# A change to a kernel

A Trainium2 kernel in raw Bass. Each change is traced through the code before it is run; then its result is given, and at the end why.

## The inputs

From the reference program:

~~~python
D_MODEL = 1024
BATCH = 1
SEQ = 2048
DEPTH = 1
MLA_HEADS = 8
MLA_Q_RANK = 256
MLA_KV_RANK = 128
MLA_NOPE_DIM = 64
MLA_ROPE_DIM = 32
MLA_QK_DIM = MLA_NOPE_DIM + MLA_ROPE_DIM
MLA_V_DIM = 64
MLA_WIDTH = MLA_HEADS * MLA_V_DIM
DSA_HEADS = 8
DSA_KV_HEADS = 2
DSA_HEAD_DIM = 64
DSA_WIDTH = DSA_HEADS * DSA_HEAD_DIM
DSA_ROT_DIM = DSA_HEAD_DIM // 4
IDX_HEADS = 8
IDX_DIM = 32
IDX_ROT_DIM = IDX_DIM // 4
INDEX_TOPK_MAX = 256
ROPE_THETA = 500000.0
Q_BLOCK = 128
NORM_EPS = 1e-6
IN_SPLITS = (
    MLA_Q_RANK, MLA_KV_RANK, MLA_ROPE_DIM, MLA_WIDTH,
    DSA_HEADS * DSA_HEAD_DIM, DSA_KV_HEADS * DSA_HEAD_DIM,
    DSA_KV_HEADS * DSA_HEAD_DIM, DSA_WIDTH,
    IDX_HEADS * IDX_DIM, IDX_DIM, IDX_HEADS,
    D_MODEL, D_MODEL,
)
D_IN = sum(IN_SPLITS)
N_MIXERS = 4
EPS = 1e-6
NEG = -1e30
BIG = 1e30
T5_BUCKETS = 32
T5_MAX_DIST = 128
ATTN_HEADS = 16
HEAD_DIM = D_MODEL // ATTN_HEADS
KV_HEADS = 4
GQA = ATTN_HEADS // KV_HEADS
SWA_WINDOW = 128
RWKV_HEAD = 64
def setup_inputs(seed=0):
    out = dict(first_inputs(seed))
    for name, value in second_inputs(seed + 1).items():
        if name != "x":
            out[name + "_2"] = value
    return out
def setup_inputs(seed=0):
    import zlib
    import numpy as np
    out = dict(_drawn_inputs(seed))
    spreads = {}
    factors = {'norm_gain': 8.0,
     'b_merge': 8.0,
     'mla_q_norm': 8.0,
     'mla_kv_norm': 8.0,
     'mla_q_gain': 8.0,
     'mla_k_gain': 8.0,
     'dsa_q_gain': 8.0,
     'dsa_k_gain': 8.0,
     'norm_g_2': 5.798,
     'a_sinks_2': 64.0}
    for name, (base, spread) in spreads.items():
        noise = np.random.default_rng([zlib.crc32(name.encode()), seed]).standard_normal(out[name].shape)
        drawn = base * np.exp(spread * noise) if base else spread * noise
        out[name] = __import__('jax').numpy.asarray(drawn.astype(out[name].dtype))
    for name, factor in factors.items():
        out[name] = (out[name] * factor).astype(out[name].dtype)
    return out
~~~

## The kernel

This version passes the check below. Parts that the changes do not touch are left out, as marked.

~~~python
import math
from contextlib import ExitStack
import numpy as np
import concourse.bass as bass
from concourse import mybir
from concourse.alu_op_type import AluOpType as ALU
F32 = mybir.dt.float32
F32R = mybir.dt.float32r
BF16 = mybir.dt.bfloat16
I32 = mybir.dt.int32
ACT = mybir.ActivationFunctionType
AX = mybir.AxisListType
P = 128
T = 2048
# ... lines 15 to 17 left out
GT = 512
NG = T // GT
EPS = 1e-6
H = 8
QK, NOPE, ROPE_M = 96, 64, 32
# ... lines 23 to 32 left out
WH, WKV, WG = 16, 4, 4
# ... lines 34 to 36 left out
class Sems:
    def __init__(self, nc):
        self.nc, self.live = nc, []
    def __call__(self, name, count=None):
        if count is None:
            self.live.append(self.nc.alloc_semaphore(name=name))
            return self.live[-1]
        return [self(f"{name}{i}") for i in range(count)]
    def end_stage(self):
        self.nc.clear_and_free_semaphores(self.live)
        self.nc.all_engine_barrier()
        self.live = []
# ... lines 49 to 91 left out
def stage_front(nc, sem, ident, a, h_dram, qkT, qbT, kbT, qiT, kiT, va, vb, wi, bias, mla):
# ... lines 93 to 95 left out
    place = lambda t, b: 6 * t + BLOCKS.index(b)
    S = 4
    stores_of = lambda z: 96 if BLOCKS[z % 6] == 5 else 32
    stored_until = lambda z: sum(stores_of(y) for y in range(z % S, z, S))
    with ExitStack() as c:
# ... lines 101 to 159 left out
        t_stored = sem("b_t_stored", S)
# ... lines 161 to 167 left out
        def free(eng, use):
            eng.wait_ge(released[ring[use] % 3], ring[use] // 3 + 1)
        def is_turned(eng, use):
            eng.wait_ge(turned, ring[use] + 1)
# ... lines 172 to 184 left out
        def _(sp):
# ... lines 186 to 230 left out
            for n in range(n_slots + 1):
                i, s = divmod(n, 12)
                if n == 12 * NT + 1:
                    sp.wait_ge(projected, 3 * NT)
                    for z in range(6 * 4 - S, 6 * 4):
                        sp.wait_ge(t_stored[z % S], stored_until(z) + stores_of(z))
# ... lines 237 to 247 left out
            for z in range(6 * NT - S, 6 * NT):
                sp.wait_ge(t_stored[z % S], stored_until(z) + stores_of(z))
            sp.wait_ge(v_stored, 32 * NT)
        @block.scalar
        def _(act):
# ... lines 253 to 294 left out
            def turn(use):
# ... lines 296 to 313 left out
                else:
                    z = place(t, j)
                    if z >= S:
                        act.wait_ge(t_stored[z % S], stored_until(z))
# ... lines 318 to 399 left out
        def _(dve):
# ... lines 401 to 410 left out
            def turn(use):
# ... lines 412 to 426 left out
                else:
                    z = place(t, j)
                    dve.wait_ge(t_hi, z + 1)
                    for r0, x0, x1 in turned_parts(j):
                        last = nc.vector.tensor_tensor(tl[0:r0, z % S, x0:x1], src[0:r0, x0:x1],
                                                       th[0:r0, z % S, x0:x1].bitcast(F32), ALU.subtract)
                    last.then_inc(done, 1)
            def evacuate(t, x):
                p = p_p[:, (3 * t + x) % 2]
                if x == 0:
                    dve.wait_ge(c_squared, 2 * t + 2)
                    for y, n in enumerate((256, 128)):
# ... lines 439 to 468 left out
            def norms(t):
# ... lines 470 to 476 left out
                if t == NT - 1:
                    dve.wait_ge(const_in, 16 * 5)
                    dve.drain()
                    for n, (h0, h1) in enumerate(((0, H), (H, H + KV))):
# ... lines 481 to 488 left out
            for n, (rd, f0) in enumerate(FREQS):
# ... lines 490 to 540 left out
        def _(pool):
# ... lines 542 to 579 left out
            def store_h(t):
                for half in range(2):
                    free(pool, ("X", t, half))
# ... lines 583 to 585 left out
            def spread_k(t):
                pool.wait_ge(c_kept, t + 1)
                if t >= 2:
                    is_turned(pool, ("B", t - 2, 3))
# ... lines 590 to 600 left out
            def gains(t):
# ... lines 602 to 608 left out
                for n, (h0, h1) in enumerate(((0, H), (H, H + KV)) if t < NT - 1 else ()):
# ... lines 610 to 635 left out
        def _(pe):
            def turn(use):
                kind, t, j = use
                r = ring[use]
                if kind == "X":
                    pe.wait_ge(x_normed, t + 1)
                    blocks = [(P, xt[:, t % 2, (4 * j + x) * P:(4 * j + x + 1) * P]) for x in range(4)]
                elif kind == "C":
                    pe.wait_ge(c_kept, t + 1)
                    blocks = [(P, cc[:, x * P:(x + 1) * P]) for x in range(3)]
                elif j < 4:
                    pe.wait_ge(roped, t + 1)
                    blocks = [(P, qk[:, t % 2, QK * (4 * j + x):QK * (4 * j + x) + P]) for x in range(4)]
                else:
# ... lines 650 to 652 left out
                    blocks = [(P, x[:, y * P:(y + 1) * P]) for y in range(4)] if j == 4 else [
# ... lines 654 to 656 left out
                for x, (r0, src) in enumerate(blocks):
                    last = nc.tensor.transpose(p_t[0:r0, r % 3, x * P:(x + 1) * P], src, ident[:])
                last.then_inc(turned, 1)
            def project(t, x, part):
                use, w = 3 * t + x, PARTS[x][1]
                if part == 0:
                    if x == 0:
                        free(pe, ("X", t, 0))
                        free(pe, ("X", t, 1))
                    if use >= 2:
                        read = use - 2
                        if read % 3 == 0:
                            pe.wait_ge(c_squared, 2 * (read // 3) + 2)
                        elif read % 3 == 1:
                            pe.wait_ge(v_lo, 3 * (read // 3) + 1)
                        else:
                            pe.wait_ge(p_kept, 2 * (read // 3) + 2)
# ... lines 674 to 680 left out
            def up_project(t, u):
                use = 4 * t + u
                if u == 0:
                    free(pe, ("C", t, 0))
# ... lines 685 to 688 left out
                if use >= 3:
                    tile, read = divmod(use - 3, 4)
                    if read < 2:
                        pe.wait_ge(q_up, 4 * tile + read + 1)
                    else:
                        pe.wait_ge(v_lo, 3 * tile + read)
# ... lines 695 to 709 left out
                if i < NT:
                    project(i, s // 4, s % 4)
                if n == 9:
                    bias.tensor(pe)
                if front_up(n) is not None:
                    up_project(*front_up(n))
                if front_turn(n) is not None:
                    turn(front_turn(n))
# ... lines 718 to 730 stand in the diff
    def act_start(self, act): ...
# ... lines 732 to 813 stand in the diff
    n_halved = [sum(halved(m) for m in range(n)) for n in range(len(units) + 1)]
    piece = {step[1:4]: x for x, step in enumerate(step for step in steps if step[0] == "S")}
    last_piece = lambda n, s: -(-units[n]["keys"][s] // GT) - 1
    n_b = [sum(len(u["blocks"]) for u in units[:n]) for n in range(len(units) + 1)]
    A = layer.score_banks
    B = 6 - A
    ring = lambda n, place: (n_b[n] + n + place) % B
# ... lines 821 to 827 stand in the diff
        tl = sb("tl", [P, S, GT], F32R)
        sums = sb("sums", [P, R, 2, 4])
        inv = sb("inv", [P, 2, 4])
        spread = sb("spread", [P, 2, GT])
        halves = sb("halves", [P, 2, GT])
        lower = sb("lower", [HD, GT])
        ot = sb("ot", [HD, 2, GT])
        p_s = c.enter_context(nc.psum_tensor(f"{tag}_p_s", [P, A, GT], F32))
        p_t = c.enter_context(nc.psum_tensor(f"{tag}_p_t", [P, B, GT], F32))
        p_o = c.enter_context(nc.psum_tensor(f"{tag}_p_o", [P, 2, GT], F32))
        scored, moved, shifted, exped, turned, hi_done, lo_done, multiplied, inverted, inv_turned, spread_done, weighed, out_done = (
            sem(f"{tag}_{n}") for n in ("scored", "moved", "shifted", "exped", "turned", "hi_done",
                                        "lo_done", "multiplied", "inverted", "inv_turned", "spread_done",
                                        "weighed", "out_done"))
        stored, lowered, totaled = sem(f"{tag}_stored", 2), sem(f"{tag}_lowered"), sem(f"{tag}_totaled")
        n_s = [sum(-(-k // GT) for u in units[:n] for k in u["keys"]) for n in range(len(units) + 1)]
        output_read = weighed if layer.packed else out_done
        layer.setup(nc, sem, space, dict(exped=exped, inverted=inverted, multiplied=multiplied, moved=moved,
# ... lines 846 to 853 stand in the diff
            for n in range(ahead):
                layer.load(sp, n)
            for n in range(len(units)):
                if n + ahead < len(units):
                    layer.load(sp, n + ahead)
                if n >= 1:
                    sp.wait_ge(out_done, n)
                    sp.dma_start(layer.store(n - 1), ot[:, (n - 1) % 2]).then_inc(stored[(n - 1) % 2], 16)
                layer.sync_unit(sp, n)
            n = len(units) - 1
            sp.wait_ge(out_done, n + 1)
            sp.dma_start(layer.store(n), ot[:, n % 2]).then_inc(stored[n % 2], 16)
            for p in range(2):
                sp.wait_ge(stored[p], 16 * len(range(p, len(units), 2)))
            layer.sync_end(sp)
        @block.tensor
        def _(pe):
            layer.pe_start(pe)
            i = 0
            behind = []
            def multiply():
                n, place, j, s0 = behind.pop(0)
                b = n_b[n] + place
                if place == 0:
                    layer.wait_values(pe, n)
# ... lines 879 to 881 left out
                out = p_o[:, n % 2, s0 * P:GT]
                v, last = layer.values(n, j), place == len(units[n]["blocks"]) - 1
                hi, lo = th[:, b % S, s0 * P:GT], tl[:, b % S, s0 * P:GT]
                if layer.packed:
# ... lines 886 to 894 left out
            def wait_bank(n, place):
                r = n_b[n] + n + place - B
                if r < 0:
                    return
                m = max(x for x in range(n + 1) if n_b[x] + x <= r)
                if r - n_b[m] - m == len(units[m]["blocks"]):
# ... lines 901 to 903 left out
            for step in steps:
                if step[0] == "S":
                    _, n, s, ch, k0, w, last = step
                    if s == 0 and ch == 0:
                        layer.wait_scores(pe, n)
                    if i >= A:
                        pe.wait_ge(moved, i - A + 1)
                    layer.scores(p_s[:, i % A, 0:w], n, s, k0, w).then_inc(scored, 1)
                    i += 1
                elif step[0] == "B":
                    _, n, place, j, s0 = step
# ... lines 915 to 917 left out
                    for s in range(s0, 4):
                        last = nc.tensor.transpose(p_t[:, ring(n, place), s * P:(s + 1) * P],
                                                   probs(n, s, j * P, P), ident[:])
                    last.then_inc(turned, 1)
                    behind.append((n, place, j, s0))
                    if len(behind) > layer.lag:
                        multiply()
                elif step[0] == "V":
                    n = step[1]
                    place = len(units[n]["blocks"])
# ... lines 928 to 933 left out
            while behind:
                multiply()
        @block.vector
        def _(dve):
            layer.dve_start(dve)
            i = 0
            for step in steps:
                if step[0] == "S":
# ... lines 942 to 950 stand in the diff
                    if ch >= 2:
                        dve.wait_ge(moved, piece[n, s, ch - 2] + 1)
                        so_far = maxes[:, n % R, s, ch - 2:ch - 1]
                    dve.wait_ge(scored, i + 1)
                    nc.vector.tensor_tensor_reduce(
                        out=probs(n, s, k0, w), in0=p_s[:, i % A, 0:w],
                        in1=layer.bias(n, s, k0, w), scale=1.0, scalar=so_far,
                        op0=ALU.add, op1=ALU.max, accum_out=maxes[:, n % R, s, ch:ch + 1]).then_inc(moved, 1)
                    i += 1
                elif step[0] == "B":
                    _, n, place, j, s0 = step
                    b = n_b[n] + place
                    if b >= S:
                        dve.wait_ge(multiplied, b - S + 1)
                    dve.wait_ge(hi_done, b + 1)
                    nc.vector.tensor_tensor(tl[:, b % S, s0 * P:GT], p_t[:, ring(n, place), s0 * P:GT],
                                            th[:, b % S, s0 * P:GT].bitcast(F32),
                                            ALU.subtract).then_inc(lo_done, 1)
                    if place == 0:
# ... lines 970 to 975 left out
                        nc.vector.reciprocal(inv[:, n % 2], sums[:, n % R, 0]).then_inc(inverted, 1)
                elif step[0] == "O":
                    n = step[1]
                    dve.wait_ge(multiplied, n_b[n + 1])
                    dve.wait_ge(spread_done, n + 1)
                    if not layer.packed:
# ... lines 982 to 991 left out
        def _(act):
            layer.act_start(act)
            for step in steps:
                if step[0] == "E":
                    _, n, s, e = step
                    k0, w = exp_pieces(units[n], s, layer.exp_width)[e]
                    act.wait_ge(shifted, n_sub(n, s) + 1)
                    if n >= R and s == 0:
                        act.wait_ge(inverted, n - R + 1)
                    nc.scalar.activation(probs(n, s, k0, w), probs(n, s, k0, w), ACT.Exp, bias=shift[:, n % R, s:s + 1],
                                         scale=layer.scale, accum_out=sums[:, n % R, e, s:s + 1]).then_inc(exped, 1)
                elif step[0] == "B":
                    _, n, place, j, s0 = step
                    b = n_b[n] + place
                    act.wait_ge(turned, b + 1)
                    if b >= S:
                        act.wait_ge(multiplied, b - S + 1)
                    nc.scalar.activation(th[:, b % S, s0 * P:GT], p_t[:, ring(n, place), s0 * P:GT],
                                         ACT.Copy).then_inc(hi_done, 1)
                elif step[0] == "V":
# ... lines 1012 to 1015 left out
                    nc.scalar.activation(spread[:, n % 2], p_t[:, ring(n, len(units[n]["blocks"]))],
                                         ACT.Copy).then_inc(spread_done, 1)
        @block.gpsimd
        def _(pool):
            layer.pool_start(pool)
            n_shifted = n_totaled = 0
            for step in steps:
                if step[0] == "S" and step[6]:
                    _, n, s, ch = step[:4]
                    n_shifted += 1
                    m = maxes[:, n % R, s, ch:ch + 1]
                    pool.wait_ge(moved, piece[n, s, ch] + 1)
                    if n >= R:
                        pool.wait_ge(exped, n_exp[n - R, s])
                    if ch:
                        nc.gpsimd.tensor_scalar(shift[:, n % R, s:s + 1], m, maxes[:, n % R, s, ch - 1:ch],
                                                -layer.scale, ALU.max, ALU.mult).then_inc(shifted, 1)
                    else:
                        nc.gpsimd.tensor_scalar(shift[:, n % R, s:s + 1], m, -layer.scale, None,
                                                ALU.mult).then_inc(shifted, 1)
                elif step[0] == "B" and step[2] == 0 and halved(step[1]):
# ... lines 1037 to 1039 left out
                    nc.gpsimd.tensor_tensor(sums[:, n % R, 0], sums[:, n % R, 0], sums[:, n % R, 1],
                                            ALU.add).then_inc(totaled, 1)
                elif step[0] == "O" and layer.packed:
# ... lines 1043 to 1055 left out
class Mla(Attention):
    scale = QK ** -0.5
    tag = "mla"
    def __init__(self, nc, qkT, va, oT, bias_job, at, lo_odd):
        self.nc, self.qkT, self.va, self.oT, self.bias_job, self.at = nc, qkT, va, oT, bias_job, at
        self.of = [(h, NG - 1 - g if h % 2 else g) for h in range(H) for g in range(NG)]
        self.units = [dict(keys=[P * (NG * g + s + 1) for s in range(4)],
                           blocks=[(j, max(0, j - 4 * g)) for j in range(4 * g + 4)])
                      for _, g in self.of]
        pairs = {("hi", 0): at, ("hi", 1): at + 7 * H_HALF // 4, ("lo", 0): at + H_HALF, ("lo", 1): lo_odd}
        self.q, self.k = ([[nc.alloc_sbuf_tensor_at(f"mla_{x}_{half}{p}", [QK, T], F32R,
                                                    offset=pairs[half, p] + H_HALF // 8 * z) for p in range(2)]
                           for half in ("hi", "lo")] for z, x in enumerate("qk"))
# ... lines 1069 to 1075 stand in the diff
        self.sems = sems
        self.none = sb("none", [P, GT])
        self.causal = sb("causal", [P, GT])
        self.in_ = sem("mla_in", 2)
        self.bias_made = sem("mla_bias_made")
        self.bias_job.start_spread(sem)
    def pool_start(self, pool):
        g = self.nc.gpsimd
# ... lines 1084 to 1091 left out
    def sync_unit(self, sp, n):
        if n % NG == 2 and n // NG < self.bias_job.pieces:
# ... lines 1094 to 1096 left out
        if n == NG * (H - 1):
            sp.wait_ge(self.sems["multiplied"], self.sems["n_b"][n])
# ... lines 1099 to 1104 left out
    def load_unit(self, sp, n):
        h, g = n // NG, n % NG
        p = h % 2
        if h == 0:
            at, blocks = slice(g * GT, (g + 1) * GT), slice(4 * g, 4 * g + 4)
            done = self.first_in[g]
        elif g == 0:
            at, blocks, done = slice(0, T), slice(0, NT), self.in_[p]
        else:
            return
        if h >= 2 and g == 0:
            sp.wait_ge(self.sems["multiplied"], self.sems["n_b"][NG * (h - 1)])
# ... lines 1117 to 1119 left out
        sp.dma_start(self.v[:, p, blocks].bitcast(F32),
# ... lines 1121 to 1128 left out
    def scores(self, out, n, s, k0, w):
        p, t = n // NG % 2, self.of[n][1] * 4 + s
        q = [x[p][:, t * P:(t + 1) * P] for x in self.q]
        k = [x[p][:, k0:k0 + w] for x in self.k]
        return mm3(self.nc.tensor, out, q, k, start=True, stop=True)
    def bias(self, n, s, k0, w):
        if k0 + w == self.units[n]["keys"][s]:
# ... lines 1136 to 1146 left out
def gate_chunks():
    return [(c0 + P * j, row + P * j, func, j if biased else None)
            for c0, row, func, count, biased in ((C_GA, 0, ACT.Silu, 4, False), (C_GB, 512, ACT.Silu, 4, False),
                                                 (C_MA, 1024, ACT.Sigmoid, 16, True))
            for j in range(count)]
H_HALF = NT * KD * P * 4
PAIRED = 2
def gate_order():
    first = [(n, g) for g in range(NG) for n in range(PAIRED)]
    return first + [(n, g) for n in range(PAIRED, len(gate_chunks())) for g in range(NG)]
def index_steps(tiles, chunks):
    order = gate_order()
    total = len(order) * KD
    keys = lambda t: P * (t + 1)
    after_top = lambda t: 8 + int(5 * keys(t) / T)
    selection = lambda t: 4 + 6.5e-3 * keys(t)
    GATE = 0.68
    cost = [8.5e-3 * keys(tiles[0])] + [8.5e-3 * (keys(t) + keys(b)) + 7 for b, t in zip(tiles, tiles[1:])] + [
        8.5e-3 * keys(tiles[-1]) + 16]
    steps, given = [("W", 0), ("W", 1)], 0
    def give(count):
        nonlocal given
        for _ in range(min(count, total - given)):
            u, k = divmod(given, KD)
            steps.append(("G", u, k))
            given += 1
            chunk, g = order[u]
            if k == KD - 1:
                if (chunk, g) == (0, NG - 1):
                    steps.append(("W", 2))
                elif (chunk, g) == (2, 1):
                    steps.append(("W", 3))
                elif g == 0 and 3 <= chunk < len(gate_chunks()) - 1:
                    steps.append(("W", chunk + 1))
    passed = 0
    for n, t in enumerate(tiles + [None]):
        before, after = tiles[n - 1] if n else None, tiles[n - 2] if n >= 2 else None
        passed += cost[n]
        share = int((total - 4) * passed / sum(cost) + 0.5) - given
        marks = []
        if t is not None:
            heads = [("I", t, h, k0, width) for h in range(H) for k0, width in chunks(t)]
            begin = 0.6 * min(0.5, selection(after) / (share * GATE)) if after is not None else 0
            marks += [(begin + (1 - begin) * (x + 0.5) / len(heads), 1, step) for x, step in enumerate(heads)]
        if before is not None:
            marks += [((i + 0.5) / HALVINGS * 0.95, 0, ("H", before, i)) for i in range(HALVINGS)]
        if after is not None:
            marks.append((after_top(after) / share, 2, ("R", after)))
        done = 0
        for place, _, step in sorted(marks):
            give(int(place * share) - done)
            done = int(place * share)
            steps.append(step)
        give(share - done)
        if t is not None:
            steps.append(("M", t))
        if before is not None:
            steps.append(("T", before))
    give(total)
    steps.append(("R", tiles[-1]))
    return steps
def index_tiles():
    return list(range(NT - 1, TOPK // P - 1, -1))
class IndexInputs:
    def __init__(self, nc, space, at, qiT, kiT, wi, h_dram, w_in, b_merge):
        self.nc, self.qiT, self.kiT, self.wi, self.h_dram, self.w_in, self.b_merge = (
            nc, qiT, kiT, wi, h_dram, w_in, b_merge)
        self.hT = [nc.alloc_sbuf_tensor_at(f"i_hT_{n}", [P, NT, KD, P], F32R, offset=at + H_HALF * x)
                   for x, n in enumerate(("hi", "lo"))]
        sb = lambda n, s, d=F32: space(f"i_{n}", s, d)
        self.q = sb("q", [P, 2, H, P], F32R)
        self.k = sb("k", [P, T], F32R)
# ... lines 1219 to 1237 left out
    def load_w(self, sp, n):
        c0 = gate_chunks()[n][0]
        sp.dma_start(self.ws[:], self.w_in[:, c0:c0 + P].rearrange("(k p) n -> p k n", p=P))\
# ... lines 1241 to 1256 left out
def stage_index(nc, sem, ident, given, space, mask, gates, after):
    with ExitStack() as c:
        sb = lambda n, s, d=F32: space(f"i_{n}", s, d)
# ... lines 1260 to 1263 left out
        last_ob = nc.alloc_sbuf_tensor_at("i_last_ob", [P, GT], F32, offset=space.ranges[0][0] - 4 * GT)
        ob = sb("ob", [P, 2, GT])
        relu = sb("relu", [P, 3, WIDE])
        score = sb("score", [P, 2, T + 8])
        above = sb("above", [P, T], BF16)
        bias = sb("bias", [P, T], BF16)
# ... lines 1270 to 1292 left out
        consts, scored, relued, summed, masked, started, signed, stepped, counted, turned, made, fixed = (
            sem(f"i_{n}") for n in ("consts", "scored", "relued", "summed", "masked", "started", "signed",
                                    "stepped", "counted", "turned", "made", "fixed"))
        block = c.enter_context(nc.Block())
        def chunks(t):
            keys = P * (t + 1)
            return [(k0, min(WIDE, keys - k0)) for k0 in range(0, keys, WIDE)]
        tiles = index_tiles()
        place = {t: x for x, t in enumerate(tiles)}
        steps = index_steps(tiles, chunks)
# ... lines 1303 to 1311 left out
        def _(sp):
# ... lines 1313 to 1317 left out
            for u, (n, g) in enumerate(order):
# ... lines 1319 to 1332 left out
        def _(pe):
            pe.wait_ge(k_in, 80)
            n = 0
            for step in steps:
                if step[0] == "I":
                    _, t, h, k0, width = step
                    x = place[t]
                    if h == 0 and k0 == 0:
# ... lines 1341 to 1343 left out
                    for y in range(0, width, GT):
                        z = min(GT, width - y)
                        last = nc.tensor.matmul(p_s[:, n % 2, y:y + z], q[:, x % 2, h],
                                                k[:, k0 + y:k0 + y + z], start=True, stop=True)
                    last.then_inc(scored, 1)
                    n += 1
                elif step[0] == "R":
                    pe.wait_ge(counted, place[step[1]] + 1)
                    nc.tensor.transpose(p_l[0:1, 0:P], left[:], ident[:]).then_inc(turned, 1)
# ... lines 1353 to 1366 left out
        def _(act):
            act.wait_ge(bias_in, 16)
            n = 0
            for step in steps:
                if step[0] == "I":
                    width = step[4]
# ... lines 1373 to 1375 left out
                    nc.scalar.activation(relu[:, n % 3, 0:width], p_s[:, n % 2, 0:width],
# ... lines 1377 to 1406 left out
        def _(pool):
# ... lines 1408 to 1443 left out
            for x, t in enumerate(tiles):
# ... lines 1445 to 1455 left out
        def _(dve):
# ... lines 1457 to 1461 left out
            for step in steps:
# ... lines 1463 to 1468 left out
                if step[0] in ("G", "H", "R"):
# ... lines 1470 to 1473 left out
                if step[0] == "I":
                    _, _, h, k0, width = step
                    dve.wait_ge(relued, n + 1)
                    r, acc = relu[:, n % 3, 0:width], score[:, x % 2, k0:k0 + width]
# ... lines 1478 to 1498 left out
                elif step[0] == "T":
# ... lines 1500 to 1517 left out
                    dve.wait_ge(turned, x + 1)
# ... lines 1519 to 1536 left out
                        nc.vector.tensor_tensor(best[:], best[:], taken[:], ALU.mult)
                        nc.vector.tensor_scalar(gone[:], taken[:], 1.0, -SENTINEL, ALU.subtract, ALU.mult)
                        dve.drain()
                        nc.vector.tensor_tensor(best[:], best[:], gone[:], ALU.add)
                        dve.drain()
                        nc.vector.match_replace(out=whole, in_to_replace=best[:], in_values=whole, imm_value=NEG)
                        dve.drain()
                    nc.vector.tensor_scalar(bias[:, 0:keys], s, NEG / 2, NEG, ALU.is_ge,
                                            ALU.mult).then_inc(made, 1)
# ... lines 1546 to 1552 stand in the diff
        self.q = early("dsa_q", [P, 2, H, P], F32R)
        self.m = early("dsa_mask", [P, 2, T], BF16)
        self.k_lo = late("dsa_k_lo", [P, KV, T], F32R)
        self.v = late("dsa_v", [P, NT, KV, P], F32R)
        self.q_in, self.m_in, self.kv_in = ([nc.alloc_semaphore(name=f"dsa_{n}{x}") for x in range(count)]
                                            for n, count in (("q_in", 2), ("m_in", 2), ("kv_in", 2)))
        self.units = [dict(keys=[P * (t + 1)] * 4, blocks=[(j, 0) for j in range(t + 1)])
                      for t in range(NT) for g in range(KV)]
    def setup(self, nc, sem, space, sems):
        self.sems = sems
    pieces = (slice(0, GT), slice(GT, T))
# ... lines 1564 to 1568 left out
    def load_late(self, sp):
        for x, at in enumerate(self.pieces):
# ... lines 1571 to 1573 left out
    def load_keys(self, sp, x, dst, half):
        at = self.pieces[x]
# ... lines 1576 to 1587 left out
        at, keys = slice(t * P, (t + 1) * P), P * (t + 1)
# ... lines 1589 to 1607 left out
    def scores(self, out, n, s, k0, w):
        t, g = n // KV, n % KV
        q = self.q[:, t % 2, 4 * g + s]
        self.nc.tensor.matmul(out, q, self.k_hi[:, g, k0:k0 + w], start=True, stop=False)
        return self.nc.tensor.matmul(out, q, self.k_lo[:, g, k0:k0 + w], start=False, stop=True)
    def bias(self, n, s, k0, w):
        return self.m[:, n // KV % 2, k0:k0 + w]
# ... lines 1615 to 1630 left out
class BiasJob:
    pieces = 4
# ... lines 1633 to 1657 left out
    def store(self, sp, piece):
        n = P // self.pieces
        sp.dma_start(self.spread[:, piece * n:(piece + 1) * n],
                     self.row[:].unsqueeze(1).broadcast_to([WH, n, 3 * P])).then_inc(self.stored, 16)
    def finish(self, sp):
        sp.wait_ge(self.stored, 16 * self.pieces)
BAND_SCALE = HD ** -0.5
UNITS = NT * WKV
CHUNKS = 3
# ... lines 1667 to 1684 left out
class FinalInputs:
    def __init__(self, nc, at, band, w_z, hT, oT):
        self.w_z, self.hT, self.oT, self.gain = w_z, hT, oT, band.gain
        self.zh, self.zl = (nc.alloc_sbuf_tensor_at(f"f_z{half}", [P, KD, D], F32R, offset=at + 2 * BAND_W * x)
                            for x, half in enumerate("hl"))
        self.hs = nc.alloc_sbuf_tensor_at("f_hs", [P, 2, 2, KD, 2 * P], F32R, offset=at + 4 * BAND_W)
        self.x = nc.alloc_sbuf_tensor_at("f_x", [P, 2, D], F32, offset=at + 6 * BAND_W)
        self.a = nc.alloc_sbuf_tensor_at("f_a", [P, KD, 2 * P], F32, offset=at + 6 * BAND_W + 8192)
        spare = [nc.alloc_sbuf_tensor_at(f"f_z_raw{x}", [P, D], F32, offset=at + 5 * BAND_W + 4096 * x) for x in range(4)]
# ... lines 1694 to 1706 left out
def stage_banded(nc, sem, ident, x1, rs, band, spread, hT, oT, at, final):
    n_slots = 3 * (UNITS + 7)
    uses = [("X", 0, 0), ("X", 0, 1)]
    for n in range(n_slots):
        if band_block(n) is not None:
            uses.append(("B",) + band_block(n))
        uses += band_turns(n)
    ring = {use: r for r, use in enumerate(uses)}
    with ExitStack() as c:
        space = Space(nc, (at + 6 * BAND_W + 8192, nc.sbuf_usable_end))
        sb = lambda n, s, d=F32: space(f"win_{n}", s, d)
# ... lines 1718 to 1734 left out
        maxes, shift, sink_arg, e_sink, sums, total = (
            sb(n, [P, 3, 4]) for n in ("maxes", "shift", "sink_arg", "e_sink", "sums", "total"))
# ... lines 1737 to 1745 left out
        (bias_in, w_hi, w_split, x_hi, projected, k_dup, v_hi, q_hi, evacuated, turned, k_hi,
         scored, moved, shifted, sink_shifted, exped, p_hi, multiplied, summed, inverted, x_normed, normed, lowered,
         out_done) = (
            sem(f"win_{n}") for n in
            ("bias_in", "w_hi", "w_split", "x_hi", "projected", "k_dup", "v_hi", "q_hi",
             "evacuated", "turned", "k_hi", "scored", "moved", "shifted", "sink_shifted", "exped", "p_hi",
             "multiplied", "summed", "inverted", "x_normed", "normed", "lowered", "out_done"))
        block = c.enter_context(nc.Block())
        last_slot, late = 12 * NT + 2, CHUNKS - 1
# ... lines 1755 to 1759 left out
        def free(eng, use):
            eng.wait_ge(released[ring[use] % 3], ring[use] // 3 + 1)
        def is_turned(eng, use):
            eng.wait_ge(turned, ring[use] + 1)
        @block.sync
        def _(sp):
# ... lines 1766 to 1769 left out
            for n in range(KD // 2):
                sp.dma_start(raw[n], band.w_qkv[late * KD // 2 + n]).then_inc(w_in_done[n], 16)
# ... lines 1772 to 1802 left out
        def _(pool):
# ... lines 1804 to 1806 left out
            def store_x(t):
                for half in range(2):
                    free(pool, ("X", t, half))
# ... lines 1810 to 1823 left out
            def add_sinks(u):
# ... lines 1825 to 1827 left out
                nc.gpsimd.tensor_tensor(total[:, u % 3], sums[:, u % 3], e_sink[:, u % 3], ALU.add)\
# ... lines 1829 to 1852 left out
        def _(pe):
            def turn(use):
                kind, t, j = use
                r = ring[use]
                if kind == "X":
                    pe.wait_ge(x_normed, t + 1)
                    blocks = [xt[:, t % 2, (4 * j + x) * P:(4 * j + x + 1) * P] for x in range(4)]
                elif kind == "K":
                    pe.wait_ge(k_dup, t + 1)
                    blocks = [kd[:, x].rearrange("p a d -> p (a d)") for x in range(4)]
                else:
                    pe.wait_ge(evacuated, CHUNKS * t + j // 2 + 2)
                    blocks = [qs[:, j // 2, 4 * (j % 2) + x].bitcast(F32) for x in range(4)]
                if r >= 3:
                    pe.wait_ge(released[r % 3], r // 3)
                for x, src in enumerate(blocks):
                    last = nc.tensor.transpose(p_t[:, r % 3, x * P:(x + 1) * P], src, ident[:])
                last.then_inc(turned, 1)
            def project(t, ch, part):
                use = CHUNKS * t + ch
                if part == 0:
                    if ch == 0:
                        free(pe, ("X", t, 0))
# ... lines 1876 to 1899 left out
            def turn_probs(u, j):
# ... lines 1901 to 1907 left out
                last.then_inc(turned, 1)
            def values(u):
                t, g = divmod(u, WKV)
                blocks = [(1, t % 4)] if t == 0 else [(0, (t - 1) % 4), (1, t % 4)]
# ... lines 1912 to 1937 left out
        def _(act):
# ... lines 1939 to 2014 left out
            for k in range(KD):
                act.wait_ge(w_in_done[k // 2], 16)
                nc.scalar.activation(wh[late][:, k], raw_of(k), ACT.Copy, scale=gain[:, k:k + 1]).then_inc(w_hi, 1)
# ... lines 2018 to 2033 left out
        def _(dve):
# ... lines 2035 to 2070 left out
            def largest(u):
                g, k0 = u % WKV, first_key(u)
# ... lines 2073 to 2088 left out
            def invert(u):
# ... lines 2090 to 2092 left out
                nc.vector.reciprocal(inv[:, u % 3], total[:, u % 3]).then_inc(inverted, 1)
# ... lines 2094 to 2131 left out
BAND_W = 16384
# ... lines 2133 to 2162 left out
        at = slice(g * 2 * P, (g + 1) * 2 * P)
# ... lines 2164 to 2177 left out
def stage_merge(nc, sem, given, gates, w_out, residual, out, rs, at, band):
# ... lines 2179 to 2181 left out
    with ExitStack() as c:
        space = Space(nc, (at, at + 5 * BAND_W), (at + 6 * BAND_W, at + 11 * BAND_W - 8192), (at + 5 * BAND_W, at + 6 * BAND_W),
# ... lines 2184 to 2460 left out
def stage_final(nc, sem, given, x1, w_out, final_gain, out, at):
# ... lines 2462 to 2464 left out
    with ExitStack() as c:
        space = Space(nc, (at + 6 * BAND_W + 16384, nc.sbuf_usable_end))
# ... lines 2467 to 2635 left out
def program(nc, a, out):
    with ExitStack() as c:
# ... lines 2638 to 2651 left out
        with ExitStack() as c1:
            bias = BiasJob(nc, c1, a["one_hot"], a["t5_table_2"], spread)
            at, end = -(-nc.sbuf_base // 64) * 64, nc.sbuf_usable_end
            rest = Space(nc, (at + 2 * H_HALF, end))
# ... lines 2656 to 2662 left out
            stage_attention(nc, sem, "mla", ident, mla, Space(nc, (kept + H_HALF // 4, end)))
# ... lines 2664 to 2667 left out
        stage_index(nc, sem, ident, index_in, Space(nc, (kept, end)), mask, gates, dsa)
# ... lines 2669 to 2674 left out
        at = -(-nc.sbuf_base // 64) * 64
# ... lines 2676 to 2690 left out
    for part, (columns, _) in enumerate(PARTS):
        for c0, n, at in columns:
# ... lines 2693 to 2723 left out
~~~

## The check

Each version is built for the chip and then run in the instruction-level simulator with its race detector on. The run must end, and the outputs must be finite and agree with the reference within bounds. A version can fail by a data race, a semaphore race, a deadlock, NaN or inf, wrong values, a read of memory that it has not written, or a refusal by the build. The simulator fills memory that was never written with NaN and refuses most reads of bytes that still belong to an earlier tile.

## Change 1, to the kernel above

~~~diff
--- before.py
+++ after.py
@@ -718,13 +718,13 @@
 class Attention:
     width = T
     ahead = 4
+    lead = 8
     output_late = 3
     split_ring = 4
     lag = 3
     score_banks = 3
     packed = True
-    small = 4
-    trail = 4
+    depth = 2
     exp_width = 2 * GT
     def pe_start(self, pe): ...
     def dve_start(self, dve): ...
@@ -732,82 +732,54 @@
     def pool_start(self, pool): ...
     def wait_bias(self, dve, n, s): ...
     def place_probs(self, space, r):
-        return space(f"{self.tag}_probs{r}", [P, self.rooms[r]])
+        return space(f"{self.tag}_probs{r}", [P, 4, self.width])
     def sync_unit(self, sp, n): ...
     def sync_end(self, sp): ...
-    rooms = (4 * T, 4 * T)
-def probs_places(units, rooms):
-    at, covers, live = [], [], []
-    r, c = 0, 0
-    for n, u in enumerate(units):
-        at.append([])
-        covers.append([])
-        for s, keys in enumerate(u["keys"]):
-            if c + keys > rooms[r]:
-                r, c = (r + 1) % len(rooms), 0
-            under = [x for x in live if x[0] == r and x[1] < c + keys and c < x[2]]
-            live = [x for x in live if x not in under] + [(r, c, c + keys, n, s)]
-            at[n].append((r, c))
-            covers[n].append(max((x[3:] for x in under), default=None))
-            c += keys
-    return at, covers
-def last_place(unit, s):
-    return max(place for place, (j, s0) in enumerate(unit["blocks"]) if s0 <= s)
 def exp_pieces(unit, s, width):
     keys = unit["keys"][s]
     if keys <= width:
         return [(0, keys)]
     half = -(-keys // (2 * P)) * P
     return [(0, half), (half, keys - half)]
-def schedule(units, covers, trail, output_late, exp_width):
-    ticks, first, read = [], [], {}
-    for n, u in enumerate(units):
-        first.append(len(ticks))
-        for place, (j, s0) in enumerate(u["blocks"]):
-            read[n, place] = len(ticks) + 1
-            ticks.append(("B", n, place, j, s0))
-        ticks.append(("V", n))
-    pieces, at, begin = [], 0, -trail
-    for n, u in enumerate(units):
-        mine = [("S", n, s, c, k0, min(GT, keys - k0), k0 + GT >= keys)
-                for s, keys in enumerate(u["keys"]) for c, k0 in enumerate(range(0, keys, GT))]
-        end = max(first[n] - trail, begin)
-        for x, step in enumerate(mine):
-            covered = covers[n][step[2]]
-            free = read[covered[0], last_place(units[covered[0]], covered[1])] if covered else 0
-            at = max(at, free, begin + (x + 1) * (end - begin) // len(mine))
-            assert at <= first[n]
-            pieces.append((at, step))
-        begin = end
-    steps, exps, late = [], [], []
+def schedule(units, behind, lead, output_late, exp_width):
+    steps, late = [], []
     blocks = 0
-    def take_scores():
-        step = pieces.pop(0)[1]
-        steps.append(step)
-        if step[6]:
-            _, n, s = step[:3]
-            exps.extend([len(steps), ("E", n, s, e)] for e in range(len(exp_pieces(units[n], s, exp_width))))
-    def take_exp():
-        steps.append(exps.pop(0)[1])
-    for x, tick in enumerate(ticks):
-        while pieces and pieces[0][0] <= x:
+    for n in range(len(units) + behind):
+        m = n - behind
+        s_steps = []
+        if n < len(units):
+            for s in range(4):
+                keys = units[n]["keys"][s]
+                for c, k0 in enumerate(range(0, keys, GT)):
+                    s_steps.append(("S", n, s, c, k0, min(GT, keys - k0), k0 + GT >= keys))
+        b_steps = [("B", m, i, j, s0) for i, (j, s0) in enumerate(units[m]["blocks"])] + [("V", m)] if m >= 0 else []
+        pending = []
+        def take_scores():
+            nonlocal pending
+            step = s_steps.pop(0)
+            steps.append(step)
+            steps.extend(pending)
+            pending = [("E", n, step[2], e) for e in range(len(exp_pieces(units[n], step[2], exp_width)))] if step[6] else []
+        for _ in range(min(lead, len(s_steps))):
             take_scores()
-        while exps and (tick[0] == "B" and tick[2] == 0 and exps[0][1][1] == tick[1]):
-            take_exp()
-        steps.append(tick)
-        blocks += tick[0] == "B"
-        if exps and exps[0][0] < len(steps) - 1:
-            take_exp()
-        while late and late[0][1] <= blocks:
-            steps.append(("O", late.pop(0)[0]))
-        if tick[0] == "V":
-            late.append((tick[1], blocks + output_late))
+        total, rest = len(b_steps), len(s_steps)
+        for x in range(total):
+            steps.append(b_steps[x])
+            blocks += steps[-1][0] == "B"
+            while late and late[0][1] <= blocks:
+                steps.append(("O", late.pop(0)[0]))
+            while s_steps and (rest - len(s_steps)) * total < (x + 1) * rest:
+                take_scores()
+        while s_steps:
+            take_scores()
+        steps += pending
+        if m >= 0:
+            late.append((m, blocks + output_late))
     return steps + [("O", n) for n, _ in late]
 def stage_attention(nc, sem, tag, ident, layer, space):
     units = layer.units
-    R, S = layer.small, layer.split_ring
-    places, covers = probs_places(units, layer.rooms)
-    steps = schedule(units, covers, layer.trail, layer.output_late, layer.exp_width)
+    R, S = layer.depth, layer.split_ring
+    steps = schedule(units, R - 1, layer.lead, layer.output_late, layer.exp_width)
     exps = [step[1:] for step in steps if step[0] == "E"]
     n_exp = {(n, s): x + 1 for x, (n, s, e) in enumerate(exps)}
     halved = lambda n: len(exp_pieces(units[n], 0, layer.exp_width)) > 1
@@ -821,7 +793,7 @@
     n_sub = lambda n, s: 4 * n + s
     with ExitStack() as c:
         sb = lambda n, s, d=F32: space(f"{tag}_{n}", s, d)
-        rooms = [layer.place_probs(space, r) for r in range(len(layer.rooms))]
+        rooms = [layer.place_probs(space, r) for r in range(R)]
         maxes = sb("maxes", [P, R, 4, 4])
         shift = sb("shift", [P, R, 4])
         th = sb("th", [P, S, GT], F32R)
@@ -846,8 +818,7 @@
                                             lo_done=lo_done, n_b=n_b, n_s=n_s, stored=stored))
         block = c.enter_context(nc.Block())
         def probs(n, s, k0, w):
-            r, c0 = places[n][s]
-            return rooms[r][:, c0 + k0:c0 + k0 + w]
+            return rooms[n % R][:, s, k0:k0 + w]
         @block.sync
         def _(sp):
             ahead = layer.ahead
@@ -942,9 +913,8 @@
                     _, n, s, ch, k0, w, last = step
                     if ch == 0:
                         layer.wait_bias(dve, n, s)
-                        if covers[n][s]:
-                            m, x = covers[n][s]
-                            dve.wait_ge(turned, n_b[m] + last_place(units[m], x) + 1)
+                        if n >= R and s == 0:
+                            dve.wait_ge(turned, n_b[n - R + 1])
                         if n >= R:
                             dve.wait_ge(shifted, n_sub(n - R, s) + 1)
                     so_far = -3e38
@@ -1069,7 +1039,7 @@
         self.v = nc.alloc_sbuf_tensor_at("mla_v", [P, 2, NT, P], F32R, offset=at + H_HALF // 4)
         self.first_in = [nc.alloc_semaphore(name=f"mla_first_in{g}") for g in range(NG)]
     def place_probs(self, space, r):
-        return self.nc.alloc_sbuf_tensor_at(f"mla_probs{r}", [P, 4 * T], F32,
+        return self.nc.alloc_sbuf_tensor_at(f"mla_probs{r}", [P, 4, T], F32,
                                             offset=self.at + (5 * r + 2) * H_HALF // 4 - r * H_HALF // 2)
     def setup(self, nc, sem, space, sems):
         sb = lambda n, s, d=F32: space(f"mla_{n}", s, d)
@@ -1546,7 +1516,6 @@
 class Dsa(Attention):
     scale = HD ** -0.5
     tag = "dsa"
-    rooms = (4 * T, 5 * T)
     def __init__(self, nc, qbT, kbT, vb, mask, oT, early, late):
         self.nc, self.qbT, self.kbT, self.vb, self.mask, self.oT = nc, qbT, kbT, vb, mask, oT
         self.k_hi = early("dsa_k_hi", [P, KV, T], F32R)
~~~

### Trace

1. The diff in order.
- `Attention`: `lead = 8` and `depth = 2` arrive; `small` and `trail` go.
- `place_probs`: the shape becomes `[P, 4, self.width]`; base `rooms`, `probs_places` and `last_place` go.
- `schedule`: the step list is rebuilt unit by unit with `behind = R - 1`.
- `stage_attention`: R falls from 4 to 2, which touches `maxes`, `shift`, `sums` and the number of rooms.
- `probs`: it indexes `rooms[n % R][:, s, ...]`.
- Vector: the `covers` wait on `turned` is replaced by one at `s == 0`.
- `Mla.place_probs`: a 3-D shape at the same offsets. `Dsa.rooms` is removed.

2. Do the Mla rooms overlap live operands? `H_HALF` = 16·8·128·4 = 65536. A room is 4·2048·4 = 32768 bytes, as before. Room 0 spans 32768..65536 from `at`. Room 1 starts at 7·16384 − 32768 = 81920 and ends at 114688. Pair hi0 is 0..16384, `v` is 16384..32768, lo0 is 65536..81920 and hi1 starts at 114688. No bytes meet, and `keys` never exceeds T = 2048, so each s fits its row.

3. Space in Dsa: room 0 stays at 32768 bytes and room 1 falls from 5·T·4 = 40960 to 32768. `maxes` falls from 256 to 128 bytes, `shift` from 64 to 32 and `sums` from 128 to 64. Every request shrinks or stays. The printed lines do not show how `Space` packs its ranges, so only a quirk there could matter.

4. Is `schedule` sound Python? `pending` is local to `schedule` and set before each `take_scores` definition, so `nonlocal` is legal. For n = 0, m = −1 and `b_steps` is empty: up to 8 scores go first, the last `while s_steps` takes any others, then `steps += pending` emits the final E. For n = len(units), `s_steps` is empty, so no S or E steps come out, and B and V of the last unit do. The inner `while s_steps and ...` cannot pop an empty list. The caller passes five arguments to five parameters.

5. Order of E against B. For unit 2, the E steps of s = 0..2 follow the next S, and those of s = 3 come no later than `steps += pending` in iteration 2. B of unit 2 appears in iteration 3. Thus every exp of a unit precedes its first B on ScalarE's queue. PE's own exp wait in lines 915 to 917 is left out; a count from `n_exp` remains reachable because `exps` is taken from the same list.

6. Is the reuse of a room ordered? Unit n overwrites the room of unit n−2. Vector waits `dve.wait_ge(turned, n_b[n - R + 1])`, which for n = 2 is `n_b[1]`: all blocks of unit 0. For n = 17 it is `n_b[16]`, all blocks of units 0..15. `turned` rises once per B, from its last transpose (V has its own `inv_turned`), and the Trainium skill's page on TensorE says matmuls complete in program order. The count therefore covers all transposes reading the room. Later s values of the unit sit behind that wait on the same queue. This closes the read-before-overwrite question.

7. The statistics with R = 2. `maxes[n % 2, s]` is rewritten after `shifted >= n_sub(n - 2, s) + 1`, so Pool has read it. Pool rewrites `shift` after `exped >= n_exp[n - R, s]`; `n_exp` keeps the last e, so both halves are counted. ScalarE rewrites `sums` after `inverted >= n - R + 1`. For n = 2 that is 1, the reciprocal of unit 0. The s = 0 wait precedes the other s values in queue order.

8. Can `inverted` deadlock ScalarE? E(n, 0) lies in iteration n. The reciprocal of unit n−2 is made at B(n−2, 0) in iteration n−1. It needs exps of unit n−2, issued in iteration n−2. For n = 31 these are iterations 31, 30 and 29. Every wait points backwards in the list.

9. Halving: is `halved` by s = 0 still consistent? For Mla g = 1 keys are 640..1024, none above 1024; for g = 2 they are 1152..1536, all above. Dsa has equal keys over s. If Dsa changes `exp_width`, equality over s still holds. No `sums[.., 1]` column is left unwritten for a halved unit.

10. Score banks: PE waits `moved >= i - A + 1`. With lead 8 and A = 3, the fourth score waits for the first move. Vector's wait on `turned` at its first S of unit n needs only transposes issued by iteration n−1, ahead of this score on PE. Pool's shift for n waits for exps of n−2. Eight leading scores therefore produce no circle.

11. The lag needs a separate look, since multiplication happens after its B. Appending block b multiplies b − 3. Vector and ScalarE at block b wait for `multiplied >= b - 3`, meaning block b − 4, issued by PE at B(b−1). O of a unit whose last block is L is placed once `blocks` reaches L + 4, just after B(L+3), where PE multiplies L. With Dsa's tiny units, b0 | b1 | b2 b3 | b4 b5: O(0) comes after b3 and before V(2), and O(1) after b4 before V(3). Unit 2's first multiply comes at b5, by when O(0) has been listed. The double-buffered `p_o` and `spread` can make progress.

12. The sync queue: `load(N)` is issued at unit N−4, after `out_done >= N - 5`, hence O(N−6). Scores of N stand in iteration N, by which B of units through N−2 are listed, at least four blocks past unit N−6, more than the needed three. Mla's reload for h waits `n_b[NG * (h - 1)]`, units below N−4; their lagging multiplies finish within unit N−4's four or more blocks. At n = 28 `multiplied` is waited to `n_b[28]`, already implied by `out_done >= 28`. Dsa's own load waits are left out; they receive `n_b` and `n_s`, whose meaning is unchanged because S and B stay in unit order.

13. The PSUM ring `(n_b[n] + n + place) % B` assumes V follows its unit's blocks before the next unit begins. `b_steps` ends in `("V", m)`, so this order holds. Lines 901 to 903 are left out and the printed half of `wait_bank` depends only on `n_b`.

14. Operands: `rooms[n % R][:, s, k0:k0 + w]` is `[P, w]`, partition first and contiguous, the same form as before for Vector, ScalarE and the transpose. `piece` unpacks `step[1:4]` = (n, s, c), matching the new tuples.

15. Weighing: the riskiest new access is the score write of unit n into the room of unit n−2, closed by `dve.wait_ge(turned, n_b[n - R + 1])`. The shallower R is carried consistently through every printed wait, and the step list gives no cycle. What remains is a left-out reference to a removed name or the packing of `Space`. The forecast is that the version passes.

Verdict before the run: it passes the check (chance of passing: 88 in 100).

### Result

The version passed the check.

## Why change 1 passed

A near version deadlocked:

~~~text
DeadlockException: Deadlock detected!
simulate(): machine quiescent with 40 timeline(s) still parked — deadlock:
  core 0 I-10677: parked on SemWait { wait: SyncWait { sync_type: semaphore, id: 120, ant_name: Some("mla_turned"), wait_mode: sem_ge_imm, wait_value: Some(37), wait_reg: None }, receive_overhead_ns: 11 }
  core 0 I-12698: parked on SemWait { wait: SyncWait { sync_type: semaphore, id: 120, ant_name: Some("mla_turned"), wait_mode: sem_ge_imm, wait_value: Some(37), wait_reg: None }, receive_overhead_ns: 4 }
[cut]
~~~

From that version to this one (the hunks that bear on the fault; 3 others are left out):

~~~diff
--- before.py
+++ after.py
@@ -733,25 +733,7 @@
     def wait_bias(self, dve, n, s): ...
     def place_probs(self, space, r):
-        return space(f"{self.tag}_probs{r}", [P, self.rooms[r]])
+        return space(f"{self.tag}_probs{r}", [P, 4, self.width])
     def sync_unit(self, sp, n): ...
     def sync_end(self, sp): ...
-    rooms = (4 * T, 4 * T)
-def probs_places(units, rooms):
-    at, covers, live = [], [], []
-    r, c = 0, 0
-    for n, u in enumerate(units):
-        at.append([])
-        covers.append([])
-        for s, keys in enumerate(u["keys"]):
-            if c + keys > rooms[r]:
-                r, c = (r + 1) % len(rooms), 0
-            under = [x for x in live if x[0] == r and x[1] < c + keys and c < x[2]]
-            live = [x for x in live if x not in under] + [(r, c, c + keys, n, s)]
-            at[n].append((r, c))
-            covers[n].append(max((x[3:] for x in under), default=None))
-            c += keys
-    return at, covers
-def last_place(unit, s):
-    return max(place for place, (j, s0) in enumerate(unit["blocks"]) if s0 <= s)
 def exp_pieces(unit, s, width):
     keys = unit["keys"][s]
@@ -797,7 +779,6 @@
 def stage_attention(nc, sem, tag, ident, layer, space):
     units = layer.units
-    R, S = layer.small, layer.split_ring
-    places, covers = probs_places(units, layer.rooms)
-    steps = schedule(units, 1, layer.lead, layer.output_late, layer.exp_width)
+    R, S = layer.depth, layer.split_ring
+    steps = schedule(units, R - 1, layer.lead, layer.output_late, layer.exp_width)
     exps = [step[1:] for step in steps if step[0] == "E"]
     n_exp = {(n, s): x + 1 for x, (n, s, e) in enumerate(exps)}
@@ -838,6 +819,5 @@
         block = c.enter_context(nc.Block())
         def probs(n, s, k0, w):
-            r, c0 = places[n][s]
-            return rooms[r][:, c0 + k0:c0 + k0 + w]
+            return rooms[n % R][:, s, k0:k0 + w]
         @block.sync
         def _(sp):
@@ -934,7 +914,6 @@
                     if ch == 0:
                         layer.wait_bias(dve, n, s)
-                        if covers[n][s]:
-                            m, x = covers[n][s]
-                            dve.wait_ge(turned, n_b[m] + last_place(units[m], x) + 1)
+                        if n >= R and s == 0:
+                            dve.wait_ge(turned, n_b[n - R + 1])
                         if n >= R:
                             dve.wait_ge(shifted, n_sub(n - R, s) + 1)
~~~

The place that could break is the reuse of a probability room while the transposes reading it are interleaved with new scores. The passing version keeps unit n in `rooms[n % R]` and waits once, at `s == 0`, for `n_b[n - R + 1]`. For Mla unit 4 that is 24: blocks of units 0 to 2, all listed in an earlier iteration.

The near version packs rows. By `probs_places`, unit 4's s = 3 row takes room 1, 1920 to 3968, over unit 3's s = 0 row at 2944 to 4608. `last_place` gives 12, so Vector waits for 24 + 12 + 1 = 37, the value in the message. Yet `schedule` lists that score just after block place 8 of unit 3 (4·17 < 9·8). Vector therefore stops before its B steps of places 9 to 12. Place 12 reuses place 9's bank (B = 3), and PE likely waits there for Vector's subtraction of place 9; those lines are left out. The 37th `turned` never comes. ScalarE's wait for block 36 also asks for 37, so the two parked instructions are likely Vector's and ScalarE's.

The deciding rule comes from the code: a wait must name work that can finish without later steps of the waiting queue. The kernel before the change kept packing safe through `free` in its own `schedule`.

On a chip. No chip run of this version is shown, and a pass in the simulator leaves that open.

The trace in hindsight. The forecast was right. Steps 6 and 10 decided it: step 6 ties the room to `n_b[n - R + 1]`, and step 10 notes that Vector's wait on `turned` needs only transposes issued by iteration n−1, which is exactly what the near version lacks. The byte offsets, the halving ranges, the lag and the Dsa block order recount as written. Steps 3, 5, 12 and 13 touched left-out lines (`Space`, PE's exp wait, the Dsa loads, the rest of `wait_bank`), and step 11 took Dsa's `output_late` and `lag` from the base class. The pass settles these doubts for this check.

To carry over. When buffer placement and step order are changed separately, compute for each overwrite the block it waits for and check that the step list places that block early enough, with the bank ring counted in. A wait that reaches into the unit still being transposed is the case to run by hand.
